# A change to a kernel

A Trainium2 kernel in raw Bass. Each change is traced through the code before it is run; then its result is given, and at the end why.

## The inputs

From the reference program:

~~~python
D_MODEL = 1024
BATCH = 1
SEQ = 256
DEPTH = 2
EPS = 1e-6
D_FF = -(-8 * D_MODEL // (3 * 256)) * 256
POOL_WINDOWS = (2, 4, 8, 16)
POOL_WIDTH = D_MODEL // 2
POOL_GROUP = POOL_WIDTH // len(POOL_WINDOWS)
HGRN_HEADS = 4
HGRN_DK = 128
HGRN_DV = (D_MODEL // 2) // HGRN_HEADS
HGRN_CHUNK = 64
HGRN_KW = HGRN_HEADS * HGRN_DK
HGRN_VW = HGRN_HEADS * HGRN_DV
HYB_IN = POOL_WIDTH + 2 * HGRN_KW + 2 * HGRN_VW
HYB_OUT = POOL_WIDTH + HGRN_VW
DIL_GROUPS = ((128, 1), (512, 4), (2048, 16))
ATT_HEADS_PER_GROUP = 8
ATT_HEAD_DIM = 64
ATT_GROUP_WIDTH = ATT_HEADS_PER_GROUP * ATT_HEAD_DIM
N_ATT_HEADS = len(DIL_GROUPS) * ATT_HEADS_PER_GROUP
ATT_QKV = 3 * len(DIL_GROUPS) * ATT_GROUP_WIDTH
ATT_OUT = ATT_GROUP_WIDTH
REL_BUCKETS = 32
REL_MAX_DIST = 2048
N_HYB = (DEPTH + 1) // 2
N_ATT = DEPTH // 2
HEAD_DIM = 128
BLOCK = 128
GRID_W = 64
NEG_INF = -1e30
RET_HEADS = D_MODEL // 256
RET_DK = 128
RET_DV = 256
RET_CHUNK = 128
RET_THETA = 10000.0
SWA_KV_HEADS = 2
def setup_inputs(seed=0):
    out = dict(first_inputs(seed))
    for name, value in second_inputs(seed + 1).items():
        if name != "x":
            out[name + "_2"] = value
    return out
def setup_inputs(seed=0):
    import zlib
    import numpy as np
    out = dict(_drawn_inputs(seed))
    spreads = {}
    factors = {'ret_norm_2': 4.264,
     'swa_q_norm_2': 8.0,
     'swa_k_norm_2': 8.0,
     'swa_sink_2': 8.0,
     'ax_q_norm_2': 8.0,
     'ax_k_norm_2': 8.0}
    for name, (base, spread) in spreads.items():
        noise = np.random.default_rng([zlib.crc32(name.encode()), seed]).standard_normal(out[name].shape)
        drawn = base * np.exp(spread * noise) if base else spread * noise
        out[name] = __import__('jax').numpy.asarray(drawn.astype(out[name].dtype))
    for name, factor in factors.items():
        out[name] = (out[name] * factor).astype(out[name].dtype)
    return out
~~~

## The kernel

This version passes the check below. Parts that the changes do not touch are left out, as marked.

~~~python
from contextlib import ExitStack
import concourse.bass as bass
from concourse import mybir
F32 = mybir.dt.float32
F32R = mybir.dt.float32r
ALU = mybir.AluOpType
ACT = mybir.ActivationFunctionType
AX = mybir.AxisListType.X
P = 128
S = 256
D = 1024
KD = D // P
EPS = 1e-6
# ... lines 14 to 24 left out
DIL_SCALE = DE ** -0.5
# ... lines 26 to 39 left out
LOADS = _n
HALVES = 2 * LOADS
BLOCK0 = {"hyb_in": 0, "qkv": 5, "even_in": 14, "odd_in": 23}
Y_DONE = [2 * FIRST[_name] for _name in ("ffn0", "qkv", "ffn1", "even_in", "mlp0", "odd_in", "mlp1")] + [HALVES]
# ... lines 44 to 66 left out
def program(nc, t):
    with ExitStack() as ctx:
# ... lines 69 to 74 left out
        ps = ctx.enter_context(nc.psum_tensor("ps", [P, 8, 512], F32))
# ... lines 76 to 81 left out
        hhi, hlo = hboth[:, 0, :, :], hboth[:, 1, :, :]
# ... lines 83 to 89 left out
        stat = sb(ctx, "stat", [P, 16])
        small = sb(ctx, "small", [P, 6, 16])
        diag = sb(ctx, "diag", [P, P])
        with ExitStack() as first:
            ada_ring = sb(first, "ada_ring", [P, 4, D])
            acc_a = sb(first, "acc_a", [P, D])
            scrow = sb(first, "scrow", [P, D])
            gg = sb(first, "gg", [P, 2, D])
            grow = sb(first, "grow", [P, D])
            with ExitStack() as r:
                xn1 = sb(r, "xn1", [P, 2, D])
# ... lines 101 to 128 left out
        with ExitStack() as r:
            xn2 = sb(r, "xn2", [P, 2, D])
# ... lines 131 to 160 left out
        def flat(bank, n=2):
# ... lines 162 to 166 left out
        def unpaired(ap, n=1):
            return ap.rearrange("p (a t i) -> p a i t", a=n, i=2)
        def in_order(ap, n=1):
            return ap.rearrange("p (a i t) -> p a i t", a=n, i=2)
# ... lines 171 to 178 left out
            if b in (12, 13):
                return (6, 1)[b - 12]
            if b < 14:
                return 2 * (b % 3)
            return 4 + 2 * ((b - (14 if b < 23 else 23)) % 2)
        def free_for(b):
            return b - 1 if b > 14 else b - 2
# ... lines 186 to 194 stand in the diff
        TURN_BANKS[3] = TURN_BANKS[1]
        def turned_ps(j, k):
            banks = TURN_BANKS[j]
            second = banks[k] in banks[:k]
            return ps[:, banks[k], second * S:(second + 1) * S]
        def bank_last(j, k):
            return max(i for i in range(KD) if TURN_BANKS[j][i] == TURN_BANKS[j][k])
        def h32_slot(j, k):
            return xn_of(j)[1][:, (k // 2) % 2, (k % 2) * S:(k % 2 + 1) * S]
# ... lines 204 to 208 left out
        def next_halves(j):
            H0 = Y_DONE[j - 1]
            return H0 + 2, H0 + 3
        SCALED = ((0, 1), (1, 4), (4, KD))
# ... lines 213 to 216 left out
        def xn_of(j):
            return (xn1, h321) if j < 4 else (xn2, h322)
# ... lines 219 to 269 left out
        def _(sp):
# ... lines 271 to 323 left out
            sp.dma_start(x[:, :, :], t["x"][0].rearrange("(t p) n -> p t n", p=P)).then_inc(s["x_in"], 16)
# ... lines 325 to 350 left out
            for i, (tt, c) in enumerate(((0, slice(0, 512)), (0, slice(512, D)), (1, slice(0, 512)),
                                         (1, slice(512, 768)), (1, slice(768, D)))):
                sp.wait_ge(s["x_ready"], 4 * 7 + i + 1)
# ... lines 354 to 356 left out
        def _(pool):
# ... lines 358 to 375 left out
            def gain_row(j):
                if j:
                    pool.wait_ge(s["gates_ready"], j)
                pool.dma_start(grow[:, :], row_of(t["norm_post"][j // 2, j % 2], D)).then_inc(s["grow_in"], 16)
# ... lines 380 to 393 left out
            pool.wait_ge(s["x_ready"], 4 * 1)
            bias_row(2)
            pool.wait_ge(s["x_ready"], 4 * 2)
# ... lines 397 to 423 left out
        def _(act):
            A = nc.scalar
            def split(H, it=0):
                if isinstance(it, int) and H >= HALVES:
# ... lines 428 to 431 left out
                if H >= 4:
                    act.wait_ge(s["pe_used"], H - 3 + 12 * it)
                A.copy(whi[:, H % 4, :], raw[:, slot(n), h * HALF:(h + 1) * HALF]).then_inc(s["hi_ready"], 1)
            def evac(b, done, kind, dst, f, tok, it=0, per=0):
                act.wait_ge(s["pe_used"], done + 12 * it)
                pair = pair_of(b)
                if kind == "B":
                    out = f[:, bass.ds(dst + per * it, 4), :].rearrange("p a (i t) -> p a i t", i=2)
                    A.copy(out, unpaired(flat(pair), 4)).then_inc(s["proj_free"], 1)
                elif kind == "A":
                    A.copy(tok[:, :, dst:dst + 512].rearrange("p a (i t) -> p a i t", i=2),
                           unpaired(flat(pair), 2)).then_inc(s["proj_free"], 1)
                else:
                    A.copy(f[:, dst[0]:dst[0] + 2, :].rearrange("p a (i t) -> p a i t", i=2),
                           unpaired(ps[:, pair, :], 2))
                    A.copy(tok[:, :, dst[1]:dst[1] + 256].rearrange("p a (i t) -> p a i t", i=2),
                           unpaired(ps[:, pair + 1, :], 2)) \
# ... lines 449 to 460 left out
            def rsqrt(dst, src, scale, sem_ln, n_ln, sem_r):
                A.activation(dst, src, ACT.Ln, bias=eps[:, 0:1], scale=scale).then_inc(sem_ln, 1)
                act.wait_ge(sem_ln, n_ln)
                A.activation(dst, dst, ACT.Exp, scale=-0.5).then_inc(sem_r, 1)
# ... lines 465 to 467 left out
            eps = small[:, 5, 0:1]
            small_n = [0]
            def square_y(p, i):
                c = slice((i % 2) * 512, (i % 2 + 1) * 512)
                y_ready(act, p, i)
                A.activation(xn_of(p)[0][:, i // 2, c], ps[:, 4 + i, :], ACT.Square,
# ... lines 474 to 486 stand in the diff
                A.activation(dst, half, ACT.Ln, bias=total, scale=1.0 / D).then_inc(s["act_step"], 1)
                act.wait_ge(s["act_step"], small_n[0])
                A.activation(dst, dst, ACT.Exp, scale=-0.5).then_inc(s[sem_root], 1)
            def root_y(p, tt):
                act.wait_ge(s["ssq_y"], 4 * p + 2 * tt + 2)
                root(small[:, 5, 1 + tt:2 + tt], stat[:, 2 * tt + 1:2 * tt + 2], small[:, 5, 5 + tt:6 + tt],
                     "mean_y", 2 * p + tt + 1, "root_y")
            def root_x(j, tt):
                act.wait_ge(s["ssq_x"], 4 * j + 2 * tt + 2)
                root(small[:, 5, 3 + tt:4 + tt], stat[:, 5 + 2 * tt:6 + 2 * tt], small[:, 5, 7 + tt:8 + tt],
                     "mean_x", 2 * j + tt + 1, "root_x")
            def norms(j):
                if j in (1, 2, 3, 4):
# ... lines 500 to 503 left out
                    if j != 3:
                        square_x(j, 0)
                    square_y(j - 1, 3)
                    root_y(j - 1, 1)
                    if j == 3:
                        square_x(j, 0)
                else:
# ... lines 511 to 518 stand in the diff
                    act.wait_ge(s["mod_ready"], KD + j)
                for k in range(KD):
                    if j < 4 and k % 2:
                        act.wait_ge(s["h32_ready"], 4 * (j - 1) + k // 2 + 1)
                        A.copy(hhi[:, k, :], h32_slot(j, k)).then_inc(s["hhi_ready"], 1)
                    elif j < 4:
                        act.wait_ge(s["turned"], 8 * j + bank_last(j, k) + 1)
                        if k >= 4:
                            act.wait_ge(s["hlo_ready"], 8 * j + k - 3)
                        A.activation(h32_slot(j, k), turned_ps(j, k), ACT.Identity, bias=shcol[:, j, k:k + 1],
                                     scale=scol[:, j, k:k + 1])
                        A.activation(hhi[:, k, :], turned_ps(j, k), ACT.Identity, bias=shcol[:, j, k:k + 1],
                                     scale=scol[:, j, k:k + 1]).then_inc(s["hhi_ready"], 1)
                    else:
                        act.wait_ge(s["turned"], 8 * j + bank_last(j, k) + 1)
                        A.activation(hhi[:, k, :], turned_ps(j, k), ACT.Copy,
                                     scale=scol[:, j, k:k + 1]).then_inc(s["hhi_ready"], 1)
                    for H in splits_after(j, k):
                        split(H)
            def swiglu(n, call):
                H0, G = 2 * n, NG1 * call
                def body(g, it=0, before=range(2), after=range(2, 6)):
                    early = isinstance(it, int) and g < 2
                    act.wait_ge(s["pe_used"], H0 + 4 if early and g == 0 else H0 + 6 * g + 2 + 12 * it)
# ... lines 543 to 548 left out
                    if not early:
                        act.wait_ge(s["pe_used"], H0 + 6 * g - 2 + 12 * it)
# ... lines 551 to 564 left out
            def swiglu_summed(n):
# ... lines 566 to 569 left out
                def high(g, it=0):
                    act.wait_ge(s["hid_ready"], G + g + 1 + 2 * it)
                    if not isinstance(it, int) or g >= 2:
                        act.wait_ge(s["pe_used"], H0 + 6 * g - 2 + 12 * it)
# ... lines 574 to 602 left out
            def mlp(n, call, iters):
                H0, G = 2 * n, NG2 * call
                def body(g, it=0, splits=range(4)):
# ... lines 606 to 609 left out
                    if not early:
                        act.wait_ge(s["pe_used"], H0 + 4 * g - 6 + 12 * it)
                    A.activation(hid2[:, g % 3, :], tmp2[:, g % 3, :], ACT.Square).then_inc(s["mhid"], 1)
                    A.activation(hidhi2[:, g % 3, :], tmp2[:, g % 3, :], ACT.Square).then_inc(s["mhid_hi"], 1)
# ... lines 614 to 633 left out
            act.wait_ge(s["ssq_x"], 4)
            A.activation(xn1[:, 1, :], x[:, 1, :], ACT.Copy, scale=small[:, 5, 4:5]).then_inc(s["diag_ready"], 1)
# ... lines 636 to 639 left out
            for k in range(KD):
# ... lines 641 to 646 left out
                if k == 0:
                    act.wait_ge(s["turned"], KD)
# ... lines 649 to 651 left out
                A.activation(h32_slot(0, k), turned_ps(0, k), ACT.Identity, bias=shcol[:, 0, k:k + 1],
                             scale=scol[:, 0, k:k + 1])
                A.activation(hhi[:, k, :], turned_ps(0, k), ACT.Identity, bias=shcol[:, 0, k:k + 1],
                             scale=scol[:, 0, k:k + 1]).then_inc(s["hhi_ready"], 1)
            act.wait_ge(s["lb_step"], 1)
            A.activation(stat[:, 12:16], stat[:, 8:12], ACT.Exp).then_inc(s["lb_act"], 1)
            fl = f1[:, :, :].rearrange("p a b -> p (a b)")
            for b in range(3):
# ... lines 660 to 669 left out
                if b == 1:
                    act.wait_ge(s["proj_free"], 2)
                    A.activation(sq1[:, :, :].rearrange("p a b -> p (a b)"), fl[:, 1024:2048], ACT.Sigmoid,
                                 scale=-1.0).then_inc(s["sig_ready"], 1)
# ... lines 674 to 680 left out
                    for h in range(HL):
                        a = h * S
                        A.activation(bandqk[:, 1024 + a:1024 + a + S], sq1[:, h, :], ACT.Copy,
                                     scale=small[:, 4, 4 + h:5 + h])
# ... lines 685 to 690 left out
            for g in range(4):
                A.activation(y1[:, g, :], ps[:, 6 + g // 2, (g % 2) * S:(g % 2 + 1) * S], ACT.Copy,
                             scale=col("pool_scale", g)).then_inc(s["pool_yc"], 1)
# ... lines 694 to 755 left out
            def dl_exp(p, hd, tt):
                a, n, k = (0, 768, 4 * p + 2 * hd) if tt else (768, 384, 4 * p + 2 * hd + 1)
                act.wait_ge(s["dl_z"], k + 1)
                A.activation(prob2[:, p % 2, hd, a:a + n], prob2[:, p % 2, hd, a:a + n], ACT.Exp, scale=-1.0,
                             bias=small[:, 0, k:k + 1], accum_out=small[:, 1, k:k + 1]).then_inc(s["dl_e"], 1)
# ... lines 761 to 764 left out
            def dl_hi(p):
                act.wait_ge(s["dl_y"], p + 1)
                A.copy(hhi[:, p, :], yd).then_inc(s["dl_yhi"], 1)
# ... lines 768 to 798 left out
            HE, HX = 2 * FIRST["even_in"], 2 * FIRST["even_out"]
# ... lines 800 to 817 left out
            def sw_exp(h):
                act.wait_ge(s["sw_z"], 2 * h + 2)
                for u in range(2):
                    p = prob3[:, h % 3, u * S:(u + 1) * S]
                    A.activation(p, p, ACT.Exp, scale=-1.0, bias=small[:, 0, 2 * h + u:2 * h + u + 1],
                                 accum_out=small[:, 1, 2 * h + u:2 * h + u + 1]).then_inc(s["sw_e"], 1)
# ... lines 824 to 836 left out
            def ret_square(h):
# ... lines 838 to 840 left out
                A.activation(sq3[:, h % 2, :], ps[:, 2, :], ACT.Square).then_inc(s["rt_sq"], 1)
# ... lines 842 to 970 left out
            H0, HO = 2 * FIRST["odd_in"], 2 * FIRST["odd_out"]
# ... lines 972 to 987 left out
            def ax_exp(h):
# ... lines 989 to 991 left out
                for u in range(2):
                    A.activation(prob3[:, h % 3, u * S:(u + 1) * S], ps[:, h % 2, u * S:(u + 1) * S], ACT.Exp,
                                 bias=small[:, 0, 2 * h + u:2 * h + u + 1],
                                 accum_out=small[:, 1, 2 * h + u:2 * h + u + 1]).then_inc(s["ax_e"], 1)
# ... lines 996 to 1005 left out
            act.wait_ge(s["pe_used"], H0 + 2)
# ... lines 1007 to 1035 left out
            act.wait_ge(s["pe_used"], H0 + 12)
# ... lines 1037 to 1046 left out
            A.activation(rs3[:, 0, :], rs3[:, 0, :], ACT.Exp, scale=-0.5).then_inc(s["ax_r"], 1)
# ... lines 1048 to 1073 left out
        def _(dve):
            V = nc.vector
            steps = [0]
            def link(ins):
                steps[0] += 1
                ins.then_inc(s["dve_step"], 1)
                dve.wait_ge(s["dve_step"], steps[0])
            def split(H, it=0):
                if isinstance(it, int) and H >= HALVES:
# ... lines 1083 to 1090 left out
            def gate_items(j, acc, ks):
                for k in ks:
                    l = GATE_ITEMS[j] + k
                    row = ada_landed(l)
                    if k == 0 and j < 2:
                        dve.wait_ge(s[f"wrow_in{j}"], 16)
                        ins = V.scalar_tensor_tensor(out=acc[:, :], in0=row, scalar=sc[:, k:k + 1], in1=gg[:, j, :],
                                                     op0=ALU.mult, op1=ALU.add)
                    elif k == 0:
                        ins = V.tensor_scalar(acc[:, :], row, sc[:, k:k + 1], None, ALU.mult)
                    else:
                        dve.wait_ge(s["ada_step"], l)
                        ins = V.scalar_tensor_tensor(out=acc[:, :], in0=row, scalar=sc[:, k:k + 1], in1=acc[:, :],
                                                     op0=ALU.mult, op1=ALU.add)
                    ins.then_inc(s["ada_step"], 1)
            def weighted_row(row, j, c):
                name, dst, k = ("b_scale", scol, c - KD) if c >= KD else ("b_shift", shcol, c)
                return V.tensor_tensor_reduce(out=row, in0=row, in1=scrow[:, :], scale=1.0, scalar=col(name, 8 * j + k),
                                              op0=ALU.mult, op1=ALU.add, accum_out=dst[:, j, k:k + 1])
# ... lines 1110 to 1117 left out
            def first_chunk(k):
                at = ADA_AT[k]
                dve.wait_ge(raw_in[at % RAW], 16 * (at // RAW + 1))
                weighted_row(raw[:, at % RAW, 0:D], 0, k)
                weighted_row(raw[:, at % RAW, D:], 0, KD + k).then_inc(s["ada_used"], 1)
# ... lines 1123 to 1125 left out
            def first_low(k):
                dve.wait_ge(s["hhi_ready"], k + 1)
                V.tensor_tensor(hlo[:, k, :], h32_slot(0, k), hhi[:, k, :].bitcast(F32), ALU.subtract) \
                    .then_inc(s["hlo_ready"], 1)
            def gate_add(j, bank):
                dve.wait_ge(s["gates_sum"], j + 1)
                dve.wait_ge(s[f"wrow_in{j % 2}"], 16 * (j // 2 + 1))
                V.tensor_tensor(gg[:, j % 2, :], flat(bank), gg[:, j % 2, :], ALU.add).then_inc(s["gate_added"], 1)
# ... lines 1134 to 1144 left out
            r_y, r_x = small[:, 5, 1:3], small[:, 5, 3:5]
            def cols_of(i):
                return slice((i % 2) * 512, (i % 2 + 1) * 512)
            def mean_y(p, tt):
                dve.wait_ge(s["ssq_y"], 4 * p + 2 * tt + 1)
                V.tensor_scalar(small[:, 5, 5 + tt:6 + tt], stat[:, 2 * tt:2 * tt + 1], 1.0 / D, EPS, ALU.mult,
                                ALU.add).then_inc(s["mean_y"], 1)
            def mean_x(j, tt):
                dve.wait_ge(s["ssq_x"], 4 * j + 2 * tt + 1)
                V.tensor_scalar(small[:, 5, 7 + tt:8 + tt], stat[:, 4 + 2 * tt:5 + 2 * tt], 1.0 / D, EPS, ALU.mult,
                                ALU.add).then_inc(s["mean_x"], 1)
            def gate_y(p, i):
                dve.wait_ge(s["ssq_y"], 4 * p + i + 1)
                if i >= 2:
                    dve.wait_ge(s["x_ready"], 4 * p + i - 1)
                V.tensor_tensor(in_order(xn_of(p)[1][:, i % 2, :]), unpaired(ps[:, 4 + i, :]),
                                in_order(gg[:, p % 2, cols_of(i)]), ALU.mult) \
                    .then_inc(s["y_gated"], 1)
            def update_x(p, i):
                tt = i // 2
                dve.wait_ge(s["root_y"], 2 * p + tt + 1)
                dve.wait_ge(s["y_gated"], 4 * p + 2 * tt + 2)
                V.scalar_tensor_tensor(out=x[:, tt, cols_of(i)], in0=xn_of(p)[1][:, i % 2, :],
                                       scalar=r_y[:, tt:tt + 1], in1=x[:, tt, cols_of(i)], op0=ALU.mult,
                                       op1=ALU.add).then_inc(s["x_ready"], 1)
            def add_y(p, i):
                y_ready(dve, p, i)
# ... lines 1172 to 1199 stand in the diff
                    .then_inc(s["xn_ready"], 1)
            def scaled_diag(j, tt):
                dve.wait_ge(s["root_x"], 2 * j + tt + 1)
                V.tensor_scalar(diag[:, :], ident[:, :], r_x[:, tt:tt + 1], None, ALU.mult) \
                    .then_inc(s["diag_ready"], 1)
            def scaled_x1(j):
                dve.wait_ge(s["root_x"], 2 * j + 2)
                for a, b in SCALED:
                    c = slice(a * P, b * P)
                    V.tensor_scalar(xn_of(j)[0][:, 1, c], x[:, 1, c], r_x[:, 1:2], None, ALU.mult) \
                        .then_inc(s["xn_ready"], 1)
            def renew(j):
# ... lines 1212 to 1219 left out
                    update_x(p, 1)
                    gate_y(p, 2)
                    gate_y(p, 3)
                    mean_x(j, 0)
                    update_x(p, 2)
                    update_x(p, 3)
# ... lines 1226 to 1236 stand in the diff
                    mean_x(j, 1)
                if j < 4:
                    scaled_diag(j, 1)
                else:
                    scaled_x1(j)
            def pre(j):
                def shifted(k):
# ... lines 1244 to 1246 left out
                    V.tensor_scalar(h32_slot(j, k), turned_ps(j, k), scol[:, j, k:k + 1], shcol[:, j, k:k + 1],
                                    ALU.mult, ALU.add).then_inc(s["h32_ready"], 1)
                if j < 4:
                    dve.wait_ge(s["mod_ready"], KD + j)
                    shifted(1)
                for k in range(KD):
                    lo = hlo[:, k, :]
                    hi = hhi[:, k, :].bitcast(F32)
                    if j < 4:
                        dve.wait_ge(s["hhi_ready"], 8 * j + k + 1)
                        V.tensor_tensor(lo, h32_slot(j, k), hi, ALU.subtract).then_inc(s["hlo_ready"], 1)
                        if k % 2 == 0 and k + 3 < KD:
                            shifted(k + 3)
                    else:
                        dve.wait_ge(s["hhi_ready"], 8 * j + bank_last(j, k) + 1)
                        V.scalar_tensor_tensor(out=lo, in0=turned_ps(j, k), scalar=scol[:, j, k:k + 1], in1=hi,
# ... lines 1263 to 1272 left out
            def swiglu(n, call, modulations=False):
                H0, G = 2 * n, NG1 * call
# ... lines 1275 to 1284 left out
                def body(g, it=0, before=range(2), after=range(2, 6)):
                    dve.wait_ge(s["gate_ready"], G + g + 1 + 2 * it)
                    V.tensor_tensor(in_order(hid1[:, g % 2, :], 2), unpaired(tmp1[:, g % 2, :], 2),
                                    unpaired(ps[:, 2 * (g % 2) + 1, :], 2), ALU.mult) \
# ... lines 1289 to 1310 left out
            def swiglu_summed(n):
                H0, G = 2 * n, NG1
                def gate_sum(g, it=0):
                    dve.wait_ge(s["pe_used"], H0 + 2 if isinstance(it, int) and g == 0 else H0 + 6 * g + 12 * it)
                    V.tensor_reduce(in_order(tmp1[:, g % 2, :], 2), parts_of(0), AX, ALU.add).then_inc(s["gate_sum"], 1)
                def value_sum(g, it=0):
                    dve.wait_ge(s["pe_used"], H0 + 4 if isinstance(it, int) and g == 0 else H0 + 6 * g + 2 + 12 * it)
                    V.tensor_reduce(in_order(hid1[:, g % 2, :], 2), parts_of(2), AX, ALU.add).then_inc(s["val_sum"], 1)
# ... lines 1319 to 1356 left out
            def mlp(n, call, iters):
                H0, G = 2 * n, NG2 * call
                def up_sum(g, it=0):
                    dve.wait_ge(s["pe_used"], H0 + 2 if isinstance(it, int) and g == 0 else H0 + 4 * g + 12 * it)
# ... lines 1361 to 1387 left out
            V.memset(small[:, 5, :], EPS).then_inc(s["one_ready"], 1)
# ... lines 1389 to 1399 left out
            V.tensor_tensor(stat[:, 8:12], col("lb", 0, 4), col("lb", 0, 4), ALU.subtract).then_inc(s["lb_step"], 1)
# ... lines 1401 to 1421 left out
            V.tensor_scalar(lbt[:, 4:8], lbt[:, 0:4], -1.0, 1.0, ALU.mult, ALU.add).then_inc(s["lb_done"], 1)
# ... lines 1423 to 1488 left out
            for c in range(2):
                dve.wait_ge(s["hyb_hi"], c + 2)
                V.tensor_tensor(hlo[:, 4 + 2 * c:6 + 2 * c, :], y1[:, 4 + 2 * c:6 + 2 * c, :],
                                hhi[:, 4 + 2 * c:6 + 2 * c, :].bitcast(F32), ALU.subtract).then_inc(s["hyb_lo"], 1)
# ... lines 1493 to 1512 left out
            def dl_scores(p, hd):
# ... lines 1514 to 1518 left out
                for tt, a, n in ((1, 0, 768), (0, 768, 384)):
# ... lines 1520 to 1524 left out
                    V.tensor_tensor_reduce(out=out.rearrange("p (g s) -> p g s", g=DG), in0=src, in1=win,
                                           scale=-DIL_SCALE, scalar=3.0e38, op0=ALU.add, op1=ALU.min,
                                           accum_out=small[:, 0, k:k + 1]).then_inc(s["dl_z"], 1)
# ... lines 1528 to 1531 left out
            def dl_rcp(p):
                dve.wait_ge(s["dl_e"], 4 * p + 4)
                V.reciprocal(small[:, 2, 4 * p:4 * p + 4], small[:, 1, 4 * p:4 * p + 4]).then_inc(s["dl_r"], 1)
# ... lines 1535 to 1537 left out
            def dl_lo(p):
                dve.wait_ge(s["dl_yhi"], p + 1)
                V.tensor_tensor(hlo[:, p, :], yd, hhi[:, p, :].bitcast(F32), ALU.subtract).then_inc(s["dl_ylo"], 1)
# ... lines 1541 to 1573 left out
            HE, HX = 2 * FIRST["even_in"], 2 * FIRST["even_out"]
# ... lines 1575 to 1586 left out
            def sw_scores(h):
# ... lines 1588 to 1592 left out
                for u in range(2):
                    win = bass.AP(full.tensor, full.offset + 3 * P - 1 - u * P, [list(full.ap[0]), [-1, S]])
                    V.tensor_tensor_reduce(out=prob3[:, h % 3, u * S:(u + 1) * S], in0=ps[:, h % 2, u * S:(u + 1) * S],
                                           in1=win, scale=-1.0, scalar=nsink[:, h:h + 1], op0=ALU.add, op1=ALU.min,
                                           accum_out=small[:, 0, 2 * h + u:2 * h + u + 1]).then_inc(s["sw_z"], 1)
# ... lines 1598 to 1620 left out
            def ret_rope(u):
# ... lines 1622 to 1631 left out
                V.tensor_tensor(f, c, r, ALU.add).then_inc(s["rp_done"], 1)
# ... lines 1633 to 1767 left out
            for q in range(11, 18):
                split(HX + q)
# ... lines 1770 to 1774 left out
            H0, HO = 2 * FIRST["odd_in"], 2 * FIRST["odd_out"]
# ... lines 1776 to 1780 left out
            def ax_rope(i):
# ... lines 1782 to 1785 left out
                link(V.tensor_tensor(r, ps[:, AX_ROT_BANK[i], :].rearrange("p (a b) -> p a b", a=2),
                                     bcast(rope[:, 1, :], 2), ALU.mult))
                V.tensor_tensor(f, f, r, ALU.add).then_inc(s["ax_roped"], 1)
            def ax_klo(i):
                dve.wait_ge(s["ax_khi"], i + 1)
                c = slice(AX_CHUNKS[i], AX_CHUNKS[i] + 512)
                V.tensor_tensor(f3rl[:, c], f3l[:, c], qkhi[:, i, :].bitcast(F32), ALU.subtract) \
                    .then_inc(s["ax_klo"], 1)
            def ax_max(h):
                dve.wait_ge(s["ax_s"], h + 1)
                V.tensor_reduce(small[:, 0, 2 * h:2 * h + 2], ps[:, h % 2, :].rearrange("p (u s) -> p u s", u=2), AX,
                                ALU.max, negate=True).then_inc(s["ax_z"], 1)
            def ax_divide(h):
                dve.wait_ge(s["ax_e"], 2 * h + 2)
                link(V.reciprocal(small[:, 4, 2 * h:2 * h + 2], small[:, 1, 2 * h:2 * h + 2]))
                for u in range(2):
                    p = prob3[:, h % 3, u * S:(u + 1) * S]
                    ins = V.tensor_scalar(p, p, small[:, 4, 2 * h + u:2 * h + u + 1], None, ALU.mult)
                ins.then_inc(s["ax_pn"], 1)
            def ax_ylo(i):
                dve.wait_ge(s["ax_hi"], i + 1)
                V.tensor_tensor(hlo[:, 2 * i:2 * i + 2, :].rearrange("p a b -> p (a b)"), ps[:, 3, :],
                                hhi[:, 2 * i:2 * i + 2, :].rearrange("p a b -> p (a b)").bitcast(F32),
# ... lines 1809 to 1830 left out
            split(HO)
            ax_divide(1)
            split(HO + 1)
# ... lines 1834 to 1842 left out
            split(HO + 2)
            ax_max(4)
            ax_rope(4)
            split(HO + 3)
# ... lines 1847 to 1850 left out
            split(HO + 4)
            split(HO + 5)
            ax_divide(5)
            ax_max(6)
            split(HO + 6)
            ax_divide(6)
            ax_ylo(2)
            ax_max(7)
            split(HO + 7)
            ax_divide(7)
            split(HO + 8)
            ax_ylo(3)
            split(HO + 9)
# ... lines 1864 to 1874 stand in the diff
                return pe.matmul(out, lhsT, rhs, start=first, stop=last, skip_group_check=True)
            def three(out, stat_hi, stat_lo, mov_hi, mov_lo, first, last):
                mm(out, stat_hi, mov_hi, first, False)
                mm(out, stat_hi, mov_lo, False, False)
                return mm(out, stat_lo, mov_hi, False, last)
            def keep_warm(n, bank):
                for _ in range(n):
                    mm(ps[:, bank, 0:P], ident[:, :], ident[:, :])
# ... lines 1883 to 1898 left out
            def proj_half(kind, pair, H, h, it=0, j=None, parts=(0, 1)):
                wh, wl = half(H, it, 2)
                for kk in parts:
# ... lines 1902 to 1904 left out
                    first, last = k == 0, k == KD - 1
                    if kind in "BM":
                        for ft in range(4 if kind == "B" else 2):
                            c = slice(ft * P, (ft + 1) * P)
                            m = three(ps[:, pair + ft // 2, (ft % 2) * S:(ft % 2 + 1) * S],
                                      wh[:, kk, c], wl[:, kk, c], paired(hhi[:, k, :]), paired(hlo[:, k, :]),
                                      first and ft % 2 == 0, last and ft % 2 == 1)
                    if kind in "AM":
                        for tt in range(2):
                            ts = slice(tt * P, (tt + 1) * P)
                            c = slice(0, 512) if kind == "A" else slice(256, 512)
                            out = ps[:, pair + tt, :] if kind == "A" else \
                                ps[:, pair + 1, tt * S:(tt + 1) * S]
                            m = three(out, hhi[:, k, ts], hlo[:, k, ts], paired(wh[:, kk, c]), paired(wl[:, kk, c]),
                                      first and (kind == "A" or tt == 0), last and (kind == "A" or tt == 1))
                if parts[-1] == 1:
                    m.then_inc(s["pe_used"], 1)
            def up(H0, it, bank, j=None):
                for h in range(2):
# ... lines 1924 to 1926 left out
                    for kk, ft in order:
                        k, c = 4 * h + kk, slice(ft * P, (ft + 1) * P)
                        if j is not None and ft == 0:
                            turned_in(j, k)
                        m = three(ps[:, bank, ft * S:(ft + 1) * S], wh[:, kk, c], wl[:, kk, c], paired(hhi[:, k, :]),
                                  paired(hlo[:, k, :]), k == 0 and ft == 0, k == KD - 1 and ft == 1)
                    m.then_inc(s["pe_used"], 1)
            def up_both(H0, it, bank, j=None):
                for h in range(2):
# ... lines 1936 to 1938 left out
                    for kk, ft in order:
                        k, c = 4 * h + kk, slice(ft * P, (ft + 1) * P)
                        if j is not None and ft == 0:
                            turned_in(j, k)
                        mm(ps[:, bank + ft, 0:S], wl[:, kk, c], paired(hhi[:, k, :]), k == 0, False)
                        m = mm(ps[:, bank + ft, :], wh[:, kk, c], hboth[:, :, k, :].rearrange("p h (i t) -> p h t i", i=2),
                               False, k == KD - 1)
                    m.then_inc(s["pe_used"], 1)
            def down_half(H, it, yhi, ylo, c, first, tokens=(0, 1), last=True):
                wh, wl = half(H, it, 1)
                for tt in tokens:
                    for nh in range(2):
                        ts, ns = slice(tt * P, (tt + 1) * P), slice(nh * 512, (nh + 1) * 512)
                        m = three(ps[:, 4 + 2 * tt + nh, :], yhi[:, c, ts], ylo[:, c, ts],
                                  paired(wh[:, 0, ns]), paired(wl[:, 0, ns]), first, False)
                if last:
                    m.then_inc(s["pe_used"], 1)
            def down(H0, it, yhi, ylo, first=False):
                for c in range(2):
                    down_half(H0 + c, it, yhi, ylo, c, first and c == 0)
            def last_down(H0, yhi, ylo, chunks=2):
                w = [half(H0 + c, 0, 1) for c in range(chunks)]
                for i in range(4):
                    ts, ns = slice((i // 2) * P, (i // 2 + 1) * P), slice((i % 2) * 512, (i % 2 + 1) * 512)
                    for c in range(chunks):
                        wh, wl = w[c]
                        m = three(ps[:, 4 + i, :], yhi[:, c, ts], ylo[:, c, ts], paired(wh[:, 0, ns]),
                                  paired(wl[:, 0, ns]), False, c == chunks - 1)
                        if i == 3:
# ... lines 1968 to 1979 stand in the diff
                        if i == 4:
                            m.then_inc(s["pe_used"], 1)
                    if i < 4:
                        m.then_inc(s["y_bank"], 1)
            def out_proj(name, n, yhi, ylo, at=0, first=True, last=True):
                for c in range(n):
                    H0, hi, lo = 2 * (FIRST[name] + at + c), yhi[:, 2 * c:2 * c + 2, :], ylo[:, 2 * c:2 * c + 2, :]
                    if last and c == n - 1:
                        last_down(H0, hi, lo)
                    else:
                        down(H0, 0, hi, lo, first and c == 0)
            def sum_gate(acc, n, bank, nh):
                m = mm(ps[:, bank + nh, :], ones[:, :], acc[:, n + nh * 512:n + (nh + 1) * 512])
# ... lines 1993 to 1997 left out
            def turn(j, warm=0):
                xn, _ = xn_of(j)
                keep_warm(warm, {1: 1, 2: 1, 3: 1, 4: 0}.get(j, 3))
                if j < 5:
                    pe.wait_ge(s["xn_ready"], j + 1)
                    for k in range(KD):
# ... lines 2004 to 2011 stand in the diff
                    for k in range(KD):
                        mm(turned_ps(j, k)[:, P:S], x[:, 1, k * P:(k + 1) * P], diag[:, :]).then_inc(s["turned"], 1)
# ... lines 2014 to 2022 stand in the diff
            def swiglu(n, call, j):
                H0, G = 2 * n, NG1 * call
                def body(g, it=0, first=False):
                    b = 2 * ((g + 1) % 2)
                    if not (isinstance(it, int) and G + g == 0):
                        pe.wait_ge(s["hid_ready"], G + g + 2 * it)
# ... lines 2029 to 2045 left out
                last_down(H0 + 6 * NG1 - 2, hid_c(hidhi1, (NG1 - 1) % 2), hid_c(hidlo1, (NG1 - 1) % 2))
            def swiglu_summed(n, j):
# ... lines 2048 to 2063 left out
                last_down(H0 + 6 * NG1 - 2, hid_c(hidhi1, (NG1 - 1) % 2), hid_c(hidlo1, (NG1 - 1) % 2))
            def hid_c(t_, g):
                return t_[:, g, :].rearrange("p (c n) -> p c n", c=2)
            def mlp(n, call, j, iters):
                H0, G = 2 * n, NG2 * call
                def body(g, it=0):
                    last = isinstance(it, int) and g == NG2 - 1
                    if not last:
                        if not (isinstance(it, int) and g == 0):
                            pe.wait_ge(s["msum"], G + g + (1, -1, 0)[(g + 1) % 3] + 3 * it)
                        up_both(H0 + 2 + 4 * g, it, UP_BANK[(g + 1) % 3])
# ... lines 2075 to 2081 stand in the diff
                for g in range(3):
                    body(g)
                with pe.Fori(1, iters) as i:
                    for g in range(3):
                        body(g, i)
                for g in range(3 * iters, NG2):
                    body(g)
            def warm_ones(n):
                for _ in range(n):
                    mm(ps[:, 4, 0:P], ones[:, :], ones[:, :])
            def first_tile(k):
                wh, wl = half(k, 0, 2)
                turned_in(0, k)
                for tt in range(2):
                    ts = slice(tt * P, (tt + 1) * P)
                    three(ps[:, tt, :], hhi[:, k, ts], hlo[:, k, ts], paired(wh[:, 0, :]), paired(wl[:, 0, :]),
                          k == 0, k == KD - 1)
                for ft in range(4):
                    c = slice(ft * P, (ft + 1) * P)
                    m = three(ps[:, 2 + ft // 2, (ft % 2) * S:(ft % 2 + 1) * S], wh[:, 1, c], wl[:, 1, c],
                              paired(hhi[:, k, :]), paired(hlo[:, k, :]), k == 0 and ft % 2 == 0,
                              k == KD - 1 and ft % 2 == 1)
                m.then_inc(s["pe_used"], 1)
# ... lines 2105 to 2107 left out
            for g in range(DG):
                mm(ps[0:8, g, 0:VLEN_DIL], vtab[:, 8 * g:8 * g + 8], voh[:, g * VLEN_DIL:(g + 1) * VLEN_DIL]) \
                    .then_inc(s["vec_dil"], 1)
            mm(ps[0:8, 3, :], vtab[:, 24:32], voh[:, 3 * VLEN_DIL:]).then_inc(s["vec_dil"], 1)
            pe.wait_ge(s["dve_step"], ROW_STEP)
            spread = h321[:, :, :].rearrange("p a b -> p (a b)")
            for nh in range(2):
                m = mm(ps[:, 6 + nh, :], ones[:, :], spread[:, nh * 512:(nh + 1) * 512])
# ... lines 2116 to 2118 left out
            for k in range(KD):
                pe.transpose(turned_ps(0, k)[:, 0:P], xn1[:, 0, k * P:(k + 1) * P], ident[:, :])
            pe.wait_ge(s["diag_ready"], 1)
            for k in range(KD):
                pe.transpose(turned_ps(0, k)[:, P:S], xn1[:, 1, k * P:(k + 1) * P], ident[:, :]) \
                    .then_inc(s["turned"], 1)
            pe.wait_ge(s["vec_dil_c"], 4)
            for k in range(KD):
# ... lines 2127 to 2131 left out
            for g in range(4):
                for i in range(2):
                    m = mm(ps[:, 6 + g // 2, (g % 2) * S:(g % 2 + 1) * S], tok1[:, i, g * P:(g + 1) * P],
# ... lines 2135 to 2139 left out
            def level_scores(lv):
# ... lines 2141 to 2155 left out
                for c in range(2 * HL):
                    cs = slice(c * P, (c + 1) * P)
                    m = mm(ps[:, bank + c // 4, (c % 4) * P:(c % 4 + 1) * P], KR[:, cs], (QG if lv else qs)[:, cs])
                m.then_inc(s["hg_scores"], 1)
            for i in range(8):
# ... lines 2161 to 2164 left out
                if i == 0:
                    pe.wait_ge(s["pool_dc"], 1)
                    for g in range(4):
                        m = mm(ps[:, 6 + g // 2, (g % 2) * S:(g % 2 + 1) * S], poolw[:, g, :], pooled[:, g, :])
# ... lines 2169 to 2174 left out
            for h in range(HL):
                m = mm(ps[:, 2, h * P:(h + 1) * P], KR[:, h * S:h * S + P], QG[:, h * S + P:(h + 1) * S])
# ... lines 2177 to 2297 left out
            for i, c in ((0, 0), (1, 0), (0, 1), (1, 1), (2, 0), (2, 1), (3, 0), (3, 1)):
# ... lines 2299 to 2303 left out
                if i == 3:
                    m.then_inc(s["pe_used"], 1)
                elif c == 1:
                    m.then_inc(s["y_bank"], 1)
# ... lines 2308 to 2311 left out
            HE, HX = 2 * FIRST["even_in"], 2 * FIRST["even_out"]
# ... lines 2313 to 2316 left out
            def sw_sums(i):
# ... lines 2318 to 2322 left out
                mm(ps[:, SWA_SSQ_BANK[i], :], ones[:, :], sq3[:, i % 2, :]).then_inc(s["nr_ssq"], 1)
# ... lines 2324 to 2371 left out
            def ret_sums(h):
# ... lines 2373 to 2375 left out
                for c in range(2):
                    m = mm(ps[:, 3, 0:S], ones[:, :], sq3[:, h % 2, c * S:(c + 1) * S], c == 0, c == 1)
                m.then_inc(s["rt_ssq"], 1)
            def even_out(e):
                hi, lo = (yhi3, ylo3) if e < 8 else (hhi, hlo)
# ... lines 2381 to 2384 left out
                down_half(HX + e, 0, hi[:, 2 * c:2 * c + 2, :], lo[:, 2 * c:2 * c + 2, :], e % 2, e == 0)
# ... lines 2386 to 2458 left out
            even_out(2)
            ret_sums(2)
            even_out(3)
            ret_out(3)
            even_out(4)
            ret_sums(3)
# ... lines 2465 to 2471 stand in the diff
            HI, HO = 2 * FIRST["odd_in"], 2 * FIRST["odd_out"]
            def ax_sums(i):
                pe.wait_ge(s["ax_sq"], i + 1)
                mm(ps[:, AX_SSQ_BANK[i], :], ones[:, :], sq3[:, i % 2, :]).then_inc(s["ax_ssq"], 1)
            def ax_rotate(i):
                pe.wait_ge(s["ax_done"], i + 1)
                c = slice(AX_CHUNKS[i], AX_CHUNKS[i] + 512)
                mm(ps[:, AX_ROT_BANK[i], :], rotm[:, :], f3l[:, c]).then_inc(s["ax_rot"], 1)
            def ax_scores(h):
# ... lines 2481 to 2489 left out
                for u in range(2):
                    q = slice((1 - u) * P, (2 - u) * P)
# ... lines 2492 to 2505 left out
            def ax_values(h):
# ... lines 2507 to 2512 left out
                for st in range(2):
                    m = mm(ps[:, 3, (h % 2) * S:(h % 2 + 1) * S], tok3[:, st, a:a + P],
                           pt4[:, h % 2, st * S:(st + 1) * S], st == 0, st == 1)
                m.then_inc(s["ax_o"], 1)
            def ax_out(i, tokens=(0, 1), last=True):
                pe.wait_ge(s["ax_lo"], i // 2 + 1)
                c = 2 * (i // 2)
                down_half(HO + i, 0, hhi[:, c:c + 2, :], hlo[:, c:c + 2, :], i % 2, i == 0, tokens, last)
            pt4 = dist
            def value_part(h, parts):
                wh, wl = half(HI + 10 + h, 0, 4)
                for kk in parts:
                    k = 4 * h + kk
                    for tt in range(2):
                        ts = slice(tt * P, (tt + 1) * P)
                        m = three(ps[:, 7, tt * S:(tt + 1) * S], hhi[:, k, ts], hlo[:, k, ts],
                                  paired(wh[:, kk, :]), paired(wl[:, kk, :]), k == 0 and tt == 0, k == KD - 1 and tt == 1)
                if parts[-1] == 3:
                    m.then_inc(s["pe_used"], 1)
# ... lines 2532 to 2585 left out
            ax_values(5)
            ax_scores(7)
            ax_turn(6)
            ax_out(4)
            ax_values(6)
            ax_turn(7)
            ax_out(5, (0,), False)
# ... lines 2593 to 2599 stand in the diff
    import numpy as np
    f = np.float32
    s_, t_ = np.arange(S)[:, None], np.arange(S)[None, :]
    out = {"ident": np.eye(P, dtype=f)}
    band = np.zeros((P, 2, 4, S), f)
    for g, win in enumerate((2, 4, 8, 16)):
        m = ((s_ <= t_) & (s_ > t_ - win)) / np.minimum(t_ + 1, win) - (s_ == t_)
# ... lines 2607 to 2652 left out
def layout(v):
# ... lines 2654 to 2657 left out
    b = np.asarray(v["ada_b"]).reshape(4, 3, D)
# ... lines 2659 to 2668 left out
    ada = np.asarray(v["ada_w"]).reshape(4, D, 3 * D)[:, :, 0:2 * D]
# ... lines 2670 to 2674 left out
def kernel(**inputs):
# ... lines 2676 to 2685 left out
    t["out"] = nc.dram_tensor("out", (1, S, D), F32, kind="ExternalOutput").ap()
# ... lines 2687 to 2691 left out
~~~

## The check

Each version is built for the chip and then run in the instruction-level simulator with its race detector on. The run must end, and the outputs must be finite and agree with the reference within bounds. A version can fail by a data race, a semaphore race, a deadlock, NaN or inf, wrong values, a read of memory that it has not written, or a refusal by the build. The simulator fills memory that was never written with NaN and refuses most reads of bytes that still belong to an earlier tile.

## Change 1, to the kernel above

~~~diff
--- before.py
+++ after.py
@@ -186,9 +186,11 @@
         SWA_SSQ_BANK = (0, 0, 1, 2, 2)
         def y_ready(eng, p, i):
             if i < 3:
-                eng.wait_ge(s["y_bank"], 3 * p + i + 1)
+                eng.wait_ge(s["y_bank"], 3 * p + max(0, p - 4) + i + 1)
             else:
                 eng.wait_ge(s["pe_used"], Y_DONE[p])
+        def last_banks(p):
+            return (4, 5) if p == 5 else (0, 1)
         TURN_BANKS = {0: (4, 5, 4, 5, 6, 7, 6, 7), 2: (0, 1, 0, 1, 6, 7, 6, 7),
                       4: (6, 7, 0, 0, 1, 1, 2, 3), 5: (4, 5, 6, 6, 7, 7, 3, 2)}
         TURN_BANKS.update({1: (2, 3, 4, 5, 4, 5, 6, 7), 2: (4, 1, 0, 1, 0, 7, 6, 7), 6: TURN_BANKS[4], 7: TURN_BANKS[5]})
@@ -474,13 +476,13 @@
                              accum_out=stat[:, i:i + 1]).then_inc(s["ssq_y"], 1)
             def square_x(j, i):
                 c = slice((i % 2) * 512, (i % 2 + 1) * 512)
-                if j > 4 and i == 3:
-                    c = slice(512, 768)
-                    act.wait_ge(s["x_half"], j - 4)
-                else:
-                    act.wait_ge(s["x_ready"], 4 * (j - 1) + i + 1) if j else act.wait_ge(s["x_in"], 16)
+                act.wait_ge(s["x_ready"], 4 * (j - 1) + i + 1) if j else act.wait_ge(s["x_in"], 16)
                 A.activation(xn_of(j)[0][:, i // 2, c], x[:, i // 2, c], ACT.Square,
                              accum_out=stat[:, 4 + i:5 + i]).then_inc(s["ssq_x"], 1)
+            def square_most(j):
+                act.wait_ge(s["x_half"], 2 * (j - 4))
+                A.activation(xn_of(j)[0][:, 1, 0:768], x[:, 1, 0:768], ACT.Square,
+                             accum_out=stat[:, 7:8]).then_inc(s["ssq_x"], 2)
             def root(dst, half, total, sem_mean, n, sem_root):
                 act.wait_ge(s[sem_mean], n)
                 small_n[0] += 1
@@ -511,8 +513,11 @@
                     square_x(j, 0)
                 square_x(j, 1)
                 root_x(j, 0)
-                square_x(j, 2)
-                square_x(j, 3)
+                if j > 4:
+                    square_most(j)
+                else:
+                    square_x(j, 2)
+                    square_x(j, 3)
                 root_x(j, 1)
             def pre(j):
                 if j < 4:
@@ -1172,28 +1177,24 @@
                 V.tensor_tensor(in_order(x[:, i // 2, cols_of(i)]), in_order(x[:, i // 2, cols_of(i)]),
                                 unpaired(ps[:, 4 + i, :]), ALU.add) \
                     .then_inc(s["x_ready"], 1)
-            def add_half(p, i):
-                y_ready(dve, p, 3)
-                c = slice(512 + i * S, 512 + (i + 1) * S)
-                V.tensor_tensor(x[:, 1, c], x[:, 1, c], unpaired(ps[:, 7, :])[:, 0, i, :], ALU.add) \
-                    .then_inc(s["x_ready" if i else "x_half"], 1)
             def total_x(j):
-                dve.wait_ge(s["ssq_x"], 4 * j + 3)
-                link(V.tensor_scalar(stat[:, 8:9], stat[:, 6:7], 1.0 / D, EPS, ALU.mult, ALU.add))
                 dve.wait_ge(s["x_ready"], 4 * j)
                 V.tensor_tensor_reduce(out=xn_of(j)[0][:, 1, 768:D], in0=x[:, 1, 768:D], in1=x[:, 1, 768:D],
-                                       scale=1.0 / D, scalar=stat[:, 8:9], op0=ALU.mult, op1=ALU.add,
+                                       scale=1.0 / D, scalar=small[:, 5, 0:1], op0=ALU.mult, op1=ALU.add,
                                        accum_out=small[:, 5, 8:9]).then_inc(s["mean_x"], 1)
-            def last_half(i):
-                dve.wait_ge(s["x_half"], 4)
-                y_ready(dve, 7, 3) if i else dve.wait_ge(s["y_bank"], 25)
-                c = slice(512 + i * S, 512 + (i + 1) * S)
-                V.tensor_tensor(in_order(x[:, 1, c]), in_order(x[:, 1, c]), unpaired(ps[:, i, 0:S]), ALU.add) \
-                    .then_inc(s["x_ready"], 1)
-            def first_of_last():
-                dve.wait_ge(s["pe_used"], HALVES - 2)
+            def first_of_last(p):
+                dve.wait_ge(s["pe_used"], Y_DONE[p] - 2)
                 V.tensor_tensor(in_order(x[:, 1, 512:D]), in_order(x[:, 1, 512:D]), unpaired(ps[:, 7, :]), ALU.add) \
                     .then_inc(s["x_half"], 1)
+            def last_half(p, i):
+                if i:
+                    y_ready(dve, p, 3)
+                else:
+                    dve.wait_ge(s["x_half"], 2 * p - 7)
+                    dve.wait_ge(s["y_bank"], 4 * p - 3)
+                c = slice(512 + i * S, 512 + (i + 1) * S)
+                V.tensor_tensor(in_order(x[:, 1, c]), in_order(x[:, 1, c]), unpaired(ps[:, last_banks(p)[i], 0:S]),
+                                ALU.add).then_inc(s["x_ready" if i or p == 7 else "x_half"], 1)
             def scaled_x(j):
                 dve.wait_ge(s["root_x"], 2 * j + 1)
                 V.tensor_scalar(xn_of(j)[0][:, 0, :], x[:, 0, :], r_x[:, 0:1], None, ALU.mult) \
@@ -1226,11 +1227,12 @@
                 else:
                     add_y(p, 0)
                     add_y(p, 1)
+                    first_of_last(p)
                     mean_x(j, 0)
                     add_y(p, 2)
                     scaled_diag(j, 0)
-                    add_half(p, 0)
-                    add_half(p, 1)
+                    last_half(p, 0)
+                    last_half(p, 1)
                     total_x(j)
                 if j < 5:
                     scaled_x(j)
@@ -1864,11 +1866,11 @@
             renew(7)
             pre(7)
             mlp(FIRST["mlp1"], 1, 4)
-            first_of_last()
+            first_of_last(7)
             for i in range(3):
                 add_y(7, i)
             for i in range(2):
-                last_half(i)
+                last_half(7, i)
         @block.tensor
         def _(pe):
             def mm(out, lhsT, rhs, first=True, last=True):
@@ -1968,12 +1970,14 @@
                             m.then_inc(s["pe_used"], 1)
                     if i < 3:
                         m.then_inc(s["y_bank"], 1)
-            def very_last_down(H0, yhi, ylo):
+            def halved_last_down(p, H0, yhi, ylo):
                 w = [half(H0 + c, 0, 1) for c in range(2)]
                 for i in range(5):
                     ts = slice((i // 2) * P, (i // 2 + 1) * P) if i < 3 else slice(P, S)
                     ns = slice((i % 2) * 512, (i % 2 + 1) * 512) if i < 3 else slice(512 + (i - 3) * S, 512 + (i - 2) * S)
-                    out = ps[:, 4 + i, :] if i < 3 else ps[:, i - 3, 0:S]
+                    out = ps[:, 4 + i, :] if i < 3 else ps[:, last_banks(p)[i - 3], 0:S]
+                    if i == 3 and p == 5:
+                        pe.wait_ge(s["x_ready"], 4 * p + 2)
                     for c in range(2):
                         m = three(out, yhi[:, c, ts], ylo[:, c, ts], paired(w[c][0][:, 0, ns]),
                                   paired(w[c][1][:, 0, ns]), i >= 3 and c == 0, c == 1)
@@ -2004,8 +2008,7 @@
                         pe.transpose(turned_ps(j, k)[:, 0:P], xn[:, 0, k * P:(k + 1) * P], ident[:, :])
                 else:
                     pe.wait_ge(s["diag_ready"], j)
-                    late = [k for k in range(KD) if TURN_BANKS[j][k] == 7]
-                    for k in [k for k in range(KD) if k not in late]:
+                    for k in range(KD):
                         mm(turned_ps(j, k)[:, 0:P], x[:, 0, k * P:(k + 1) * P], diag[:, :])
                 if j < 4:
                     pe.wait_ge(s["diag_ready"], j + 1)
@@ -2014,9 +2017,6 @@
                 else:
                     for i, (a, b) in enumerate(SCALED):
                         pe.wait_ge(s["xn_ready"], 6 + 3 * (j - 4) + i)
-                        if j > 4 and i == 1:
-                            for k in late:
-                                mm(turned_ps(j, k)[:, 0:P], x[:, 0, k * P:(k + 1) * P], diag[:, :])
                         for k in range(a, b):
                             pe.transpose(turned_ps(j, k)[:, P:S], xn[:, 1, k * P:(k + 1) * P], ident[:, :]) \
                                 .then_inc(s["turned"], 1)
@@ -2075,7 +2075,7 @@
                     pe.wait_ge(s["mhid_lo"], G + g + 1 + 3 * it)
                     hi, lo = hid_c(hidhi2, g % 3), hid_c(hidlo2, g % 3)
                     if last:
-                        (very_last_down if call else last_down)(H0 + 2 + 4 * g, hi, lo)
+                        halved_last_down(7 if call else 5, H0 + 2 + 4 * g, hi, lo)
                     else:
                         down(H0 + 4 + 4 * g, it, hi, lo, isinstance(it, int) and g == 0)
                 up_both(H0, 0, UP_BANK[0], j)
@@ -2465,7 +2465,7 @@
             for e in range(5, 14):
                 even_out(e)
             pe.wait_ge(s["rt_lo"], 4)
-            last_down(HX + 14, hhi[:, 6:8, :], hlo[:, 6:8, :])
+            halved_last_down(4, HX + 14, hhi[:, 6:8, :], hlo[:, 6:8, :])
             turn(5, 1)
             mlp(FIRST["mlp0"], 0, 5, 4)
             turn(6, 1)
@@ -2593,7 +2593,7 @@
             ax_values(7)
             ax_out(5, (1,))
             pe.wait_ge(s["ax_lo"], 4)
-            last_down(HO + 6, hhi[:, 6:8, :], hlo[:, 6:8, :])
+            halved_last_down(6, HO + 6, hhi[:, 6:8, :], hlo[:, 6:8, :])
             turn(7, 1)
             mlp(FIRST["mlp1"], 1, 7, 4)
 def constants():
~~~

### Trace

1. Hunks in order.
 - `y_ready`: `y_bank` target gains `max(0, p - 4)`; `last_banks(p)` gives PSUM (4,5) for p=5, else (0,1).
 - ACT: `square_x` loses its `x_half` branch; new `square_most(j)` squares `x[:,1,0:768]` into `stat[:,7:8]`, waits `x_half`, increments `ssq_x` by 2; `norms` uses it for j>4.
 - DVE: `add_half` goes; `total_x` loses the `stat[:,8:9]` step and takes `small[:,5,0:1]`; `first_of_last(p)` and `last_half(p,i)` are generalised.
 - `renew`: `first_of_last(p)` before `mean_x`, two `last_half` calls in place of `add_half`. The tail passes 7.
 - PE: `halved_last_down(p,...)` with a wait on `x_ready` for p=5; `turn` no longer delays bank 7; `mlp`, even_out and odd_out call the halved version (p=5/7, 4, 6).

2. Count of `y_bank`. Phases 0 to 3 give three increments each, as the old target `3 * p + i + 1` requires: 12 in all. `halved_last_down` increments under `if i < 4`, so four per phase for p=4 to 7. Totals after each phase: 16, 20, 24, 28, that is 4p. The old constant 25 agrees with the old code: 21 before phase 7 plus 4.

3. `y_ready` against that count. p=4: 13, 14, 15 for i=0,1,2. p=5: 15+1+1=17, 18, 19. p=6: 21, 22, 23. p=7: 25, 26, 27. Each target is the increment of its own piece i, so the first three banks are waited for correctly.

4. Is `last_half(p,0)` ordered after its piece? It reads `ps[:, last_banks(p)[0], 0:S]`, which PE writes at i=3, the fourth piece, whose increment brings `y_bank` to 4p. The wait printed is `dve.wait_ge(s["y_bank"], 4 * p - 3)`. At p=4 that is 13, the increment of piece i=0; i=3 reaches 16. At p=5: 17 against 20. At p=6: 21 against 24. At p=7: 25 against 28; 25 was the right value only while phases 4 to 6 gave three each.

5. Does another wait cover it? DVE in `renew(5)` passes `add_y(4,0)` at 13, `add_y(4,1)` at 14, `first_of_last(4)` on `pe_used` at `Y_DONE[4] - 2`, `mean_x(5,0)` on `ssq_x`, `add_y(4,2)` at 15, and `scaled_diag(5,0)` on `root_x` 11. The strongest PE evidence is 15, the piece i=2. `root_x(5,0)` on ACT follows squares of x tile 0, which depend on `x_ready` 17 and 18, from the adds of pieces 0 and 1; it says nothing about i=3. The wait `x_half >= 2*4-7 = 1` is met by `first_of_last(4)`, whose `pe_used` target is reached before `halved_last_down` increments anything (its two `pe_used` increments come at i=4). So nothing orders the DVE read of bank 0 after the six matmuls of i=3.

6. Could the i=3 write already be ordered by order on PE? `y_bank` at 15 is attached to the last matmul of i=2; matmuls complete in program order, so it proves i=2 and earlier, while i=3 comes later. The read and the write use the same bank and all partitions. The Trainium skill says that a TensorE write with a VectorE read on one bank and quadrant together is a PSUM collision, which the hardware does not arbitrate. This is an unordered pair, whatever the actual timing.

7. `last_half(p,1)`: `y_ready(dve, p, 3)` waits `pe_used >= Y_DONE[p]`, met by the second increment at i=4 (c=1). It reads `last_banks(p)[1]`, written at i=4. That one is sound.

8. `first_of_last(p)`: bank 7 in the halved version is touched by no piece, since i=0..2 use banks 4 to 6. At `Y_DONE[p] - 2` all earlier down halves into bank 7 are complete. For p=4, `Y_DONE[4]` is `2 * FIRST["mlp0"]`, the end of even_out. The bytes agree.

9. Does the p=5 wait deadlock? Before i=3 PE waits `x_ready >= 22`. Counts: 20 after phase 4 (`add_y` 0 to 2 and `last_half(4,1)`; `last_half(4,0)` goes to `x_half`), then `add_y(5,0)` and `add_y(5,1)` make 22. They need `y_bank` 17 and 18, issued before the wait. Progress is assured, and banks 4 and 5 have been read.

10. `x_half`: two per phase for p=4,5,6, then one at p=7. ACT waits 2 at j=5, 4 at j=6, 6 at j=7. `last_half(7,0)` waits 7, the increment of `first_of_last(7)`. Consistent. At p=7 `x_ready` gets 28+1 to 28+5, matching the five output DMAs.

11. `ssq_x` increment of 2: `root_x(j,1)` waits 4j+4, and 4j+2 plus 2 gives it. Is an increment of 2 legal? The Trainium skill overview asks compute semaphores to increment by 1; whether the builder refuses 2 is not shown by any printed line. It remains a lesser risk.

12. `total_x`: `small[:,5,0:1]` is EPS from `V.memset(small[:, 5, :], EPS)`, and ACT's `eps` reads the same column; it stays unwritten by the visible code (columns 1 to 8 are used). With `stat[:,7]` times 1/D as the Ln input and the total as bias, the mean is complete: 0:768 on ACT, 768:1024 on DVE. The removed `ssq_x` wait guarded the read of `stat[:,6]`, now gone; the two scratch ranges of xn row 1 are disjoint.

13. `turn`: for j=5 the bank 7 writes now follow `diag_ready`, incremented by `scaled_diag(j,0)` on DVE after `first_of_last` in the same FIFO queue, so bank 7 has been read. `TURN_BANKS[5]` and `[7]` lack banks 0 and 1; `TURN_BANKS[6]` lacks 4 and 5. The new banks do not meet the turns.

14. Earlier users of banks 0 and 1 at p=4 and p=6 end behind `rt_lo` 4 and `ax_lo` 4, whose full chains are partly left out; no fault can be drawn there.

15. Weighing: the first certain fault is at p=4, where DVE's `last_half(4,0)` reads bank 0 while only piece i=2 is known complete. Phases 5, 6 and 7 repeat it. A stale sum could follow, but the unordered access is met first and exists on every schedule. A refusal over the increment of 2 is possible but unsupported. The forecast is a PSUM data race.

Verdict before the run: it fails with a data race (chance of passing: 4 in 100).

### Result

The version failed with a data race.

~~~text
PsumBankConflict: PSUM bank conflict (core 0): DVE READ(ps) and the earlier PE WRITE(ps) both use PSUM bank 0, partitions 0-31, and nothing orders them: the earlier instruction is PE instruction #5079 and engine DVE is only synchronized with PE instructions through #5073.
Prior Instruction I-9512 :  PE Matmult out=[dt.float32@ps_set:[[4096, 128], [1, 256]]] in=[dt.float32r@whi_set+3584:[[4096, 128], [1, 128], [128, 2]], dt.float32r@hboth_set+3968:[[4096, 128], [1, 128]]] start_tensor_calc=False stop_tensor_calc=True tile_size=(128, 128) tile_position=(0, 0)  update:S[y_bank]++1
Current Instruction I-4420 : DVE TensorTensor wait:S[y_bank]>=13 out=[dt.float32@x_set+1536:[[2048, 128], [1, 256]]] in=[dt.float32@x_set+1536:[[2048, 128], [1, 256]], dt.float32@ps_set:[[4096, 128], [1, 2], [2, 128]]] op=AluOpType.add  update:S[x_half]++1
~~~

## Trying a fix

Step 4 of the trace found this fault: the message's DVE `y_bank>=13` is `4 * p - 3` at p=4, whereas PE #5079, the last bank 0 write, brings `y_bank` to 16. The repair must wait for `4 * p`, which also corrects phases 5, 6 and 7.

~~~diff
--- before.py
+++ after.py
@@ -1192,5 +1192,5 @@
                 else:
                     dve.wait_ge(s["x_half"], 2 * p - 7)
-                    dve.wait_ge(s["y_bank"], 4 * p - 3)
+                    dve.wait_ge(s["y_bank"], 4 * p)
                 c = slice(512 + i * S, 512 + (i + 1) * S)
                 V.tensor_tensor(in_order(x[:, 1, c]), in_order(x[:, 1, c]), unpaired(ps[:, last_banks(p)[i], 0:S]),
~~~

The targets become 16, 20, 24 and 28, each reached by the last matmul of piece i=3, so the read of the first extra bank follows its write. PE needs nothing from `last_half` before that increment; at p=5 it needs only the two earlier adds. The remaining risks are a split in left-out lines that waits for the later `pe_used` increments of phase 5, an unordered earlier reader of banks 0 and 1 at p=6, and the increment of 2. They look small. Chance of passing: 86 in 100.

The patched version passed the check.

The pass confirms that waiting for the increment of piece i=3 orders the read of the first extra bank, in all four phases (the patched version was not run on a chip). It cures the fault with exactly the order needed: no part of the change is given up, and the printed code shows no other place to mend. The forecast's risks about a split and an earlier reader of banks 0 and 1 were guesses at left-out lines; the check reported neither.

## Why change 1 failed

The rule is that a wait on a counting semaphore orders a read after a write only if its target cannot be reached before the increment that follows that write; otherwise something else must order the two, such as another wait. The deciding count comes from the code. That PE writes and DVE reads of one bank and quadrant must be kept apart is stated by the Trainium skill's PSUM page and enforced by the simulator.

Before the change, the constant 25 was right: 7 × 3 + 4. A chip could be harmed too: nothing keeps the read from colliding or fetching old sums (not run).

The trace in hindsight. Steps 4 and 5 decided it, and both hold. The patched version differs from the failing one only in this wait, so its pass settles for build and simulator the doubt of step 11: the `ssq_x` increment of 2 is accepted. It also supports steps 9, 10, 12 and 13 on the deadlock, the `x_half` counts, the EPS operand and the turn banks. Step 14 rested on left-out lines; the pass reports no conflict there.

To carry over. When a routine that signals a counting semaphore is used for more phases, recompute every wait that counts its increments, and check that no target can be reached before the increment of the piece read, unless another wait already orders the read after that piece.
